# A change to a kernel

A Trainium2 kernel in Tile. Each change is traced through the code before it is run; then its result is given, and at the end why.

## The inputs

From the reference program:

~~~python
D_MODEL = 1024
BATCH = 1
SEQ = 512
DEPTH = 1
N_MEM = 256
M_HEADS = 4
M_HEAD_DIM = 128
M_WIDTH = M_HEADS * M_HEAD_DIM
M_CONV = 4
M_CHUNK = 64
A_HEADS = 8
A_NOPE = 64
A_ROPE = 32
A_QK = A_NOPE + A_ROPE
A_VDIM = 64
A_WIDTH = A_HEADS * A_VDIM
A_Q_RANK = 256
A_KV_RANK = 128
ROPE_THETA = 10000.0
Q_BLOCK = 128
X_HEADS = 4
X_HEAD_DIM = D_MODEL // X_HEADS
N_EXPERTS = 32
TOP_K = 4
D_EXPERT = D_MODEL
SWIGLU_ALPHA = 1.702
SWIGLU_LIMIT = 7.0
MOE_BLOCK = 128
DN_ALPHA = (2.0 * DEPTH) ** 0.25
DN_BETA = (8.0 * DEPTH) ** -0.25
EPS = 1e-5
IN_SPLITS = (A_Q_RANK, A_KV_RANK, A_ROPE, M_WIDTH, M_WIDTH, M_WIDTH, M_HEADS, M_HEADS, D_MODEL, D_MODEL)
IN_OFFSETS = tuple(int(v) for v in np.cumsum(IN_SPLITS)[:-1])
D_IN = int(sum(IN_SPLITS))
kernel_name = 'hybrid_mlstm_mla_gated_moe_deepnorm'
~~~

The reference program's inputs, by name, type and shape:

~~~text
x: float32 [1, 512, 1024]
mem: float32 [1, 256, 1024]
positions: int32 [1, 512]
w_in: float32 [1, 1024, 4008]
b_igate: float32 [1, 4]
b_fgate: float32 [1, 4]
conv_w: float32 [1, 4, 512]
conv_b: float32 [1, 512]
w_mq: float32 [1, 4, 128, 128]
w_mk: float32 [1, 4, 128, 128]
g_mhead: float32 [1, 512]
w_mskip: float32 [1, 512]
g_qlat: float32 [1, 256]
g_kvlat: float32 [1, 128]
w_uq: float32 [1, 256, 768]
w_ukv: float32 [1, 128, 1024]
w_br_m: float32 [1, 512, 1024]
w_br_a: float32 [1, 512, 1024]
w_mix_out: float32 [1, 1024, 1024]
ln1_g: float32 [1, 1024]
ln1_b: float32 [1, 1024]
w_cq: float32 [1, 1024, 1024]
w_ckv: float32 [1, 1024, 2048]
w_co: float32 [1, 1024, 1024]
ln2_g: float32 [1, 1024]
ln2_b: float32 [1, 1024]
w_router: float32 [1, 1024, 32]
b_router: float32 [1, 32]
w_gu: float32 [1, 32, 1024, 2048]
b_gu: float32 [1, 32, 2048]
w_dn: float32 [1, 32, 1024, 1024]
b_dn: float32 [1, 32, 1024]
ln3_g: float32 [1, 1024]
ln3_b: float32 [1, 1024]
~~~

## The kernel

This version passes the check below. Parts that the changes do not touch are left out, as marked.

~~~python
import math
from contextlib import ExitStack
import numpy as np
import concourse.bass as bass
import concourse.tile as tile
from concourse import mybir
from concourse.bass import ts, ds
F32 = mybir.dt.float32
F32R = mybir.dt.float32r
BF = mybir.dt.bfloat16
I32 = mybir.dt.int32
U32 = mybir.dt.uint32
AF = mybir.ActivationFunctionType
OP = mybir.AluOpType
# ... lines 15 to 19 left out
NONE = 8192
CAP = 192
# ... lines 22 to 92 left out
def half(t, n):
    return t[n] if isinstance(t, list) else t[:, ts(n, 512)]
class Trunk:
# ... lines 96 to 98 left out
        self.nlo, self.pool_share = 0, ()
# ... lines 100 to 106 left out
    def split(self, hi, lo, src, lo_eng=None):
        nc = self.nc
        return nc.scalar.copy(hi, src).ins, (lo_eng or nc.vector).tensor_sub(lo, src, hi.bitcast(F32)).ins
    def weight(self, src, shape, raw=None):
        if raw is None:
            raw = self.fetch(src, shape)
        p = self.turn("w")
        hi = p.tile([128] + shape, F32R, name="whi", tag="whi")
        lo = p.tile([128] + shape, F32R, name="wlo", tag="wlo")
        e = self.lo_engine()
        self.split(hi, lo, raw, e)
        return hi, lo
    def weight_small(self, src, shape):
        raw = self.t2("wraw2", shape)
        self.nc.sync.dma_start(raw, src)
        hi, lo = self.rt("ws", "wh2", shape), self.rt("ws", "wl2", shape)
        self.split(hi, lo, raw)
# ... lines 124 to 128 left out
    def ps(self, name, tag="c", dt=F32, shape=(512,)):
        return self.psum.tile([128] + list(shape), dt, name=name, tag=tag, bufs={"tp": 2, "f": 2, "c": 4, "ga": 2, "gb": 2, "y": 2}[tag])
    def mm3(self, out, w, x, start, stop):
        mm = self.nc.tensor.matmul
        mm(out, w[0], x[0], start=start, stop=False)
        mm(out, w[0], x[1], start=False, stop=False)
        mm(out, w[1], x[0], start=False, stop=stop)
    def rstd(self, dst, var, scale=1.0):
        nc = self.nc
        nc.scalar.activation(dst, var, AF.Ln, bias=self.eps[:dst.shape[0]], scale=scale)
        nc.scalar.activation(dst, dst, AF.Exp, scale=-0.5)
    def rstd_col(self, dst, var):
        nc = self.nc
        nc.gpsimd.tensor_scalar(dst, var, EPS, None, op0=OP.add)
        nc.gpsimd.tensor_tensor(dst, dst, self.mhalf, op=OP.pow)
    def rings(self, kind, *pools):
        seq = sorted((i / n, j) for j, (p, n) in enumerate(pools) for i in range(n))
        self.ring[kind] = [[pools[j][0] for _, j in seq], 0]
    def turn(self, kind):
        r = self.ring[kind]
        r[1] += 1
        return r[0][(r[1] - 1) % len(r[0])]
    def fetch(self, src, shape):
        raw = self.turn("r").tile([128] + shape, F32, name="raw", tag="raw")
        self.nc.sync.dma_start(raw, src)
# ... lines 154 to 160 stand in the diff
        nc.gpsimd.dma_start(self.cols, a["cols"])
        self.eps = p.tile([128, 1], F32, name="eps")
        nc.vector.memset(self.eps, EPS)
        self.mhalf = p.tile([128, 1], F32, name="mhalf")
        nc.gpsimd.memset(self.mhalf, -0.5)
        ij = p.tile([128, 128], F32, name="ij")
        nc.gpsimd.iota(ij, pattern=[[1, 128]], base=0, channel_multiplier=-1, allow_small_or_imprecise_dtypes=True)
        self.ident = p.tile([128, 128], F32, name="ident")
        nc.vector.tensor_scalar(self.ident, ij, 0.0, None, op0=OP.is_equal)
        self.identr = p.tile([128, 128], F32R, name="identr")
        nc.vector.tensor_scalar(self.identr, ij, 0.0, None, op0=OP.is_equal)
# ... lines 172 to 174 left out
        nc.vector.tensor_scalar(self.onesr, ij, 0.0, 1.0, op0=OP.mult, op1=OP.add)
        self.cen = p.tile([128, 128], F32, name="cen")
        nc.vector.tensor_scalar(self.cen, self.ident, 1.0 / 128, None, op0=OP.subtract)
# ... lines 178 to 180 left out
    def load_xT(self):
        nc, a = self.nc, self.a
        self.xT = []
        p = self.turn("w")
        raw = self.turn("r").tile([128, 8, 128], F32, name="raw", tag="raw")
        wh, wl = [p.tile([128, 8, 128], F32R, name=n, tag=n) for n in ("whi", "wlo")]
        self.w0 = wh, wl
        for k in range(8):
            if k % self.W0 == 0:
                c = slice(k, k + self.W0)
                nc.sync.dma_start(raw[:, c], a["wt"][0][:, c])
            xr = self.t2("xraw")
            nc.sync.dma_start(xr, a["xT"][k * 128:(k + 1) * 128, :])
            if k % self.W0 == 0:
                self.split(wh[:, c], wl[:, c], raw[:, c])
            hi, lo = self.rt("xT", "xTh"), self.rt("xT", "xTl")
            self.split(hi, lo, xr)
            self.xT.append((hi, lo))
    def proj_tile(self, i, name):
        w = self.weight(self.a["wt"][i], [8, 128]) if i else self.w0
# ... lines 201 to 220 left out
    def small_tile(self):
# ... lines 222 to 245 left out
        pp = [self.rows.tile([128, 768], F32, name=f"pp{i}", tag="row") for i in range(2)]
# ... lines 247 to 274 left out
        self.sel = p.tile([36, 4, 128], F32, name="sel")
        nc.gpsimd.memset(self.sel, 1.0)
        for r in (0, 32):
            t = self.sel[r:r + 4]
            nc.gpsimd.affine_select(t, t, pattern=[[1, 4], [0, 128]], compare_op=OP.is_equal, fill=0.0,
                                    base=0, channel_multiplier=-1)
# ... lines 281 to 316 left out
    def mlstm_head(self, h):
# ... lines 318 to 337 left out
        for j in range(4):
# ... lines 339 to 346 left out
            nc.gpsimd.affine_select(dt[:, :128], dt[:, :128], pattern=[[1, 128]], compare_op=OP.is_ge, fill=0.0,
                                    base=0, channel_multiplier=-1)
# ... lines 349 to 400 left out
        for tiles, c0, n in (((5, 6), 28, 256), ((7,), 30, 128)):
# ... lines 402 to 446 left out
    def mla_pair(self, g):
# ... lines 448 to 454 left out
        for par in range(2):
# ... lines 456 to 474 left out
            for b in range(4):
# ... lines 476 to 483 left out
                pt = self.ps("pt", "tp")
                for kb in range(b + 1):
                    nc.tensor.transpose(pt[:, ts(kb, 128)], p[:, ts(kb, 128)], self.ident)
                src = pt.rearrange("p (k q) -> p k q", q=128)
# ... lines 488 to 510 left out
        for _ in range(self.FILL[at]):
# ... lines 512 to 547 left out
    def project_tok(self, lhs, wsrc, place, bank="c", mid=lambda: None):
        ws = []
        for k in range(8):
# ... lines 551 to 554 left out
            raw = self.fetch(wsrc[k], [1024])
# ... lines 556 to 574 left out
    def layer_norm(self, z, out, gb, add=None):
# ... lines 576 to 588 left out
    def transpose_tok(self, x, b, xT):
        nc = self.nc
        for g in range(2):
            pt = self.ps("pt", "tp")
# ... lines 593 to 597 left out
    def mixer(self):
# ... lines 599 to 603 left out
        with ExitStack() as es:
            E = es.enter_context
            self.pA = E(tc.tile_pool(name="pA", bufs=1, side="right"))
            self.rows = E(tc.tile_pool(name="rows", bufs=2, side="right"))
            self.pg = E(tc.tile_pool(name="pg", bufs=1, side="right"))
# ... lines 609 to 636 left out
    def memory_early(self):
# ... lines 638 to 643 left out
        for k in range(4):
            raw = self.t2("mraw", [2, 256])
# ... lines 646 to 658 left out
    def memory_kv(self):
        nc, tc, a = self.nc, self.tc, self.a
        memT = []
        for k in range(4):
            raw = self.t2("mraw", [2, 256])
# ... lines 664 to 668 left out
        for i in range(4):
            raw = self.t2("kraw", [2, 256])
# ... lines 671 to 688 left out
    def cross(self, K, V):
        nc, tc, a = self.nc, self.tc, self.a
        oT = []
        for h in range(4):
            q = []
            for i in range(2):
                w = self.weight(a["wcq"][2 * h + i], [8, 128])
                o = self.ps("cq", "f")
                for t in range(2):
                    c = ts(t, 256)
                    for k in range(8):
                        self.mm3(o[:, c], (w[0][:, k], w[1][:, k]), (self.x1T[k][0][:, c], self.x1T[k][1][:, c]), k == 0, k == 7)
                hi, lo = self.rt("cq", "cqh"), self.rt("cq", "cql")
                self.split(hi, lo, o)
                q.append((hi, lo))
            pT = [(self.rt("cq", "cph"), self.rt("cq", "cpl")) for _ in range(2)]
            for b in range(4):
                s = self.ps("cs")
                for i in range(2):
                    self.mm3(s[:, :256], (q[i][0][:, ts(b, 128)], q[i][1][:, ts(b, 128)]), K[2 * h + i], i == 0, i == 1)
                p = self.softmax(s, 256, 1.0 / 16)
                pt = self.ps("cpt", "tp")
                for j in range(2):
                    nc.tensor.transpose(pt[:, ts(j, 128)], p[:, ts(j, 128)], self.ident)
                for j in range(2):
                    self.split(pT[j][0][:, ts(b, 128)], pT[j][1][:, ts(b, 128)], pt[:, ts(j, 128)])
            for i in range(2):
                o = self.ps("co")
                n, c = divmod(2 * h + i, 4)
                for j in range(2):
                    v = V[j, n]
                    self.mm3(o, (v[0][:, ts(c, 128)], v[1][:, ts(c, 128)]), pT[j], j == 0, j == 1)
                hi, lo = self.rt("mix", "oh"), self.rt("mix", "ol")
                self.split(hi, lo, o)
                oT.append((hi, lo))
        return oT
    def dense(self):
        nc, tc, a = self.nc, self.tc, self.a
        with ExitStack() as es:
            E = es.enter_context
            self.base = E(tc.tile_pool(name="base", bufs=1, side="right"))
            self.pt2 = E(tc.tile_pool(name="t2", bufs=8, side="right"))
            self.tags(self.base, xT=16)
            self.tags(self.pt2, t2=8)
            self.mixer()
# ... lines 734 to 739 stand in the diff
            self.mix = [self.gated(m) for m in range(8)]
            gb = self.gains("ln1")
            x1d = self.dram.tile([512, 1024], F32, name="x1d")
            self.x1T = [(self.rt("xT", "x1h"), self.rt("xT", "x1l")) for _ in range(8)]
            def xtile(src, b):
                t = self.pb.tile([128, 1024], F32, name="x1", tag="x1", bufs=2)
                nc.gpsimd.dma_start(t, src[ts(b, 128), :])
                return t
            def residual(t, po):
                for n in range(2):
                    nc.vector.scalar_tensor_tensor(half(t, n), half(t, n), ALPHA, po[n], op0=OP.mult, op1=OP.add)
            done = []
            def turn():
                while done:
                    self.transpose_tok(*done.pop(0), self.x1T)
            for b, po in self.project_tok(self.mix, a["wmix"], [None] * 3 + ["y"] * 4 + ["t2"], mid=turn):
# ... lines 756 to 759 left out
                done.append((t, b))
            turn()
            kv = self.memory_kv()
            oT = self.cross(*kv)
            gb = self.gains("ln2")
            self.router_init()
            def finish():
                while done:
                    b, t = done.pop(0)
# ... lines 769 to 775 stand in the diff
                for n in range(2):
                    nc.gpsimd.dma_start(t[n], x1d[ts(b, 128), ts(n, 512)])
                residual(t, po)
                self.layer_norm(t, t, gb)
                for n in range(2):
# ... lines 781 to 787 stand in the diff
        nc.gpsimd.dma_start(self.wr, a["wr"])
        self.br = p.tile([128, 32], F32, name="br")
        nc.gpsimd.dma_start(self.br, a["br"].to_broadcast([128, 32]))
        self.io32 = p.tile([128, 32], F32, name="io32")
        nc.gpsimd.iota(self.io32, pattern=[[1, 32]], base=0, channel_multiplier=0, allow_small_or_imprecise_dtypes=True)
        io = self.t2("placesf", [CAP])
        nc.gpsimd.iota(io, pattern=[[1, CAP]], base=1, channel_multiplier=0, allow_small_or_imprecise_dtypes=True)
        self.places = p.tile([128, CAP], BF, name="places")
        nc.vector.tensor_copy(self.places, io)
        self.tri = p.tile([128, 128], BF, name="tri")
        nc.vector.tensor_scalar(self.tri, self.ij, 0.0, None, op0=OP.is_gt)
        self.onesb = p.tile([128, 128], BF, name="onesb")
        nc.vector.memset(self.onesb, 1.0)
        self.M = p.tile([128, 4, 32], BF, name="M")
        self.pm = p.tile([128, 4, 32], F32, name="pm")
        self.VT = p.tile([128, 4, 32, 8], BF, name="VT")
        self.G = p.tile([128, 4, 32], F32, name="G")
# ... lines 805 to 819 stand in the diff
        for g in range(2):
            pt = self.ps("pt", "tp")
            for j in range(4):
                nc.tensor.transpose(pt[:, ts(j, 128)], half(x2, g)[:, ts(j, 128)], self.ident)
            nc.scalar.copy(xt[g].rearrange("p k t -> p (k t)"), pt)
        o = self.ps("lg", "tp")
# ... lines 826 to 829 left out
        mx = st.tile([128, 8], F32, name="mx", tag="mx")
        nc.vector.max(mx, lg[:, 0])
        ix = st.tile([128, 8], U32, name="ix", tag="ix")
        nc.vector.max_index(ix, mx, lg[:, 0])
        ixf = st.tile([128, 4], F32, name="ixf", tag="ixf")
        nc.vector.tensor_copy(ixf, ix[:, :4])
        eq = st.tile([128, 32, 4], F32, name="eq", tag="eq", bufs=2)
        nc.vector.tensor_tensor(eq, self.io32[:, :, None].to_broadcast([128, 32, 4]),
                                ixf[:, None, :].to_broadcast([128, 32, 4]), op=OP.is_equal)
        M = self.M[:, b]
        with nc.allow_low_precision(reason="0 or 1"):
            nc.vector.reduce_sum(M, eq, axis=AX.X)
        pp = self.ps("pp", "tp")
# ... lines 843 to 845 left out
        nc.vector.scalar_tensor_tensor(self.pm[:, b], pp[:, :32], 1.0, M, op0=OP.add, op1=OP.mult)
        g = st.tile([128, 8], F32, name="g", tag="g")
        nc.vector.tensor_scalar(g[:, 4:5], mx[:, 0:1], -1.0, None, op0=OP.mult)
        nc.scalar.activation(g[:, 0:4], mx[:, 0:4], AF.Exp, bias=g[:, 4:5], accum_out=g[:, 5:6])
        nc.scalar.activation(lg[:, 1], lg[:, 0], AF.Exp, bias=g[:, 4:5])
        nc.vector.reciprocal(g[:, 6:7], g[:, 5:6])
        nc.vector.scalar_tensor_tensor(self.G[:, b], lg[:, 1], g[:, 6:7], M, op0=OP.mult, op1=OP.mult)
        self.gate_parts(self.VT[:, b, :, 2:5], self.G[:, b], 32)
# ... lines 854 to 860 left out
    def router_end(self):
        nc, p = self.nc, self.route
        pc = self.ps("pc", "tp")
        for b in range(4):
            nc.tensor.matmul(pc[:, :32], self.onesb, self.M[:, b], start=b == 0, stop=b == 3)
        self.countf = p.tile([128, 32], F32, name="countf")
        nc.vector.tensor_copy(self.countf, pc[:, :32])
        self.count = p.tile([1, 32], I32, name="count")
        nc.vector.tensor_copy(self.count, pc[0:1, :32])
        self.most = p.tile([1, 1], I32, name="most")
        m = p.tile([1, 1], F32, name="mostf")
        nc.vector.reduce_max(m, pc[0:1, :32], axis=AX.X)
        nc.vector.tensor_copy(self.most, m)
    def one_hots(self, e, pool):
        oh = pool.tile([128, 4, CAP], BF, name="oh", tag="oh", bufs=1)
        for b in range(4):
            self.nc.gpsimd.tensor_scalar(oh[:, b], self.places, self.pm[:, b, e:e + 1], None, op0=OP.is_equal)
        return oh
# ... lines 879 to 903 stand in the diff
            self.bdn = self.weight_32(a["bdn"])
        pt = self.ps("pgt", "tp")
        nc.tensor.transpose(pt[:32, :128], self.G[:, b], self.ident)
        gh, gl = self.rt("cq", "gth", [128]), self.rt("cq", "gtl", [128])
        self.split(gh[:32], gl[:32], pt[:32, :128])
        for n in range(2):
            o = self.ps("pbd", "f")
            self.mm3(o, (gh[:32], gl[:32]), (self.bdn[n][0][:32], self.bdn[n][1][:32]), True, True)
            nc.vector.scalar_tensor_tensor(half(x2, n), half(x2, n), ALPHA, o, op0=OP.mult, op1=OP.add)
            nc.sync.dma_start(self.based[ts(b, 128), ts(n, 512)], half(x2, n))
    def weight_32(self, src):
        res = []
        for n in range(2):
            raw = self.t2("bdnraw")
            self.nc.gpsimd.dma_start(raw[:32], src[:, ts(n, 512)])
            hi, lo = self.rt("cq", "bdnh"), self.rt("cq", "bdnl")
            self.split(hi[:32], lo[:32], raw[:32])
            res.append((hi, lo))
        return res
    def x_tiles(self, xg, x=None, part=(0, 1)):
        nc = self.nc
        x = x or self.mx.tile([128, 8, 2, 128], F32R, name="xe", tag="xe", bufs=self.XB)
        for g in part:
            self.turn4(x[:, 4 * g:4 * g + 4], xg[:, ts(g, 512)], "xt")
        return x
    def turn4(self, out, src, name):
        pt = self.ps(name, "tp")
        for j in range(4):
            self.nc.tensor.transpose(pt[:, ts(j, 128)], src[:, ts(j, 128)], self.ident)
        self.split(out[:, :, 0], out[:, :, 1], pt.rearrange("p (k t) -> p k t", t=128))
    def swiglu(self, pg, pl, g, l):
        nc = self.nc
        nc.vector.tensor_scalar(g, pg, 7.0, None, op0=OP.min)
        a = nc.scalar.activation(g, g, AF.Gelu_apprx_sigmoid)
# ... lines 938 to 974 stand in the diff
        r = slice(64 * half, 64 * half + 64)
        for j in range(n):
            nc.tensor.transpose(pt[:, ts(j, 64)], src[:, ts(j, 128)], self.ident[r, r])
        v = pt[:, :n * 64].rearrange("p (k t) -> p k t", t=64)
        self.split(out[:, :, 0:64], out[:, :, 64:128], v)
# ... lines 980 to 1007 stand in the diff
        self.more = m = {"x": p.tile([128, 8, 128], F32R, name="mrx", bufs=1),
                         "h": [p.tile([128, 4, 128], F32R, name=f"mrh{i}", bufs=1) for i in range(2)],
                         "xg": p.tile([64, 1024], F32, name="mrxg", bufs=1)}
        nc.gpsimd.memset(m["xg"], 0.0)
        order = [(x, part, k) for e in range(33) for x, parts in ((e, (0, 1)), (e - 1, (2,))) if 0 <= x < 32
                 for part in parts for k in range(8)]
        start = {key[:2]: i for i, key in enumerate(order) if key[2] == 0}
        raws, ready_w = {}, {}
        self.nfetch = self.nsplit = 0
        def fetch_to(cnt):
            while self.nfetch < min(cnt, len(order)):
                e, part, k = key = order[self.nfetch]
# ... lines 1020 to 1059 stand in the diff
            split_to(self.at + self.lead.pop(0))
        def weights(e, part):
            return lambda k: ready_w[e, part, k]
        def routing(e):
            route[e] = self.route_expert(e, self.mx, self.oh, self.SL)
# ... lines 1065 to 1126 stand in the diff
        rv = nc.values_load(self.most[0:1, 0:1], min_val=0, max_val=512)
        with tc.If(rv > CAP):
            big = p.tile([128, 4, 4, 32], F32, name="ovb", tag="hx", bufs=self.HB)
            s = p.tile([128, 16, 32], F32, name="ovs", tag="hx", bufs=self.HB)
            block, place, t, pos = [big[:, i] for i in range(4)]
            ext, first, last, c = s[:, 0], s[:, 1], s[:, 2], s[:, 3]
            pp = [s[:, 4 + 2 * i:6 + 2 * i].rearrange("p a b -> p (a b)") for i in range(2)]
            nc.vector.tensor_scalar(ext, self.countf, float(CAP), None, op0=OP.is_gt)
            for lim in (CAP + 128.0, CAP + 256.0):
# ... lines 1136 to 1145 left out
            nc.vector.tensor_copy(last, pp[k][:, 32:])
            nc.vector.tensor_sub(first, last, ext)
            nc.vector.tensor_scalar(pos, self.pm, 1.0, None, op0=OP.subtract)
            nc.vector.tensor_scalar(block, pos, float(CAP), None, op0=OP.is_ge)
            nc.vector.tensor_scalar(place, pos, CAP + 128.0, None, op0=OP.is_ge)
            nc.vector.tensor_scalar(t, pos, CAP + 256.0, None, op0=OP.is_ge)
            nc.vector.tensor_add(place, place, t)
            nc.vector.tensor_add(t, place, block)
            nc.vector.scalar_tensor_tensor(place, place, -128.0, pos, op0=OP.mult, op1=OP.add)
            nc.vector.tensor_scalar(place, place, 1.0 - CAP, None, op0=OP.add)
            nc.vector.tensor_add(t, t, first[:, None, :].to_broadcast([128, 4, 32]))
            nc.vector.tensor_mul(block, block, t)
            n = s[:, 8, 0:1]
            nc.vector.tensor_copy(n, last[:, 31:32])
            ni = p.tile([1, 1], I32, name="ovn", tag="ixx", bufs=5)
            nc.vector.tensor_copy(ni, n[0:1])
            total = nc.values_load(ni[0:1, 0:1], min_val=0, max_val=15)
# ... lines 1163 to 1167 left out
                w = self.wraw.tile([128, 1024], F32, name="raw", tag="raw")
                nc.sync.dma_start(w, src.rearrange("o p n -> (o p) n"))
                return w
            def turn(src, out):
                pt = self.ps("ot", "tp")
                for j in range(4):
                    nc.tensor.transpose(pt[:, ts(j, 128)], src[:, ts(j, 128)], self.ident)
                nc.vector.tensor_copy(out.rearrange("p k t -> p (k t)"), pt)
            with tc.For_i(0, total, 1):
                nc.vector.tensor_scalar(ctr, ctr, 1.0, None, op0=OP.add)
                r = s[:, 9]
                nc.vector.tensor_scalar(t, block, ctr, None, op0=OP.is_equal)
                for i, src in enumerate((place, self.G)):
                    nc.vector.tensor_mul(pos, t, src)
                    nc.vector.reduce_sum(r[:, 4 * i:4 * i + 4], pos, axis=AX.X)
                vt = p.tile([128, 4, 8], BF, name="ovt", tag="ovt", bufs=1)
                nc.vector.tensor_copy(vt, self.VT[:, :, 0, :])
                self.gate_parts(vt[:, :, 2:5], r[:, 4:8], 4)
                nc.vector.tensor_scalar(c, first, ctr, None, op0=OP.is_lt)
                nc.vector.tensor_scalar(ext, last, ctr, None, op0=OP.is_ge)
                nc.vector.tensor_mul(c, c, ext)
                nc.vector.tensor_mul(c, c, self.io32)
                nc.vector.reduce_sum(s[:, 8, 2:3], c, axis=AX.X)
                ei = p.tile([1, 1], I32, name="ove", tag="ixx", bufs=5)
                nc.vector.tensor_copy(ei, s[0:1, 8, 2:3])
                reg = nc.sync.value_load(ei[0:1, 0:1], min_val=0, max_val=31)
                o = self.ps("osl", "tp")
                oh = p.tile([128, 4, CAP], BF, name="ooh", tag="oh", bufs=1)
                for b in range(4):
                    nc.gpsimd.tensor_scalar(oh[:, b, :128], self.places[:, :128], r[:, b:b + 1], None, op0=OP.is_equal)
                    nc.tensor.matmul(o[:, 0:8], oh[:, b, :128], vt[:, b, :], start=b == 0, stop=b == 3)
                ix, gate = self.slot(o[:, 0:8], p, "m")
                self.gather(self.xg, ix)
                xh = p.tile([128, 2, 8, 128], F32, name="oxh", tag="xe", bufs=self.XB)
                x, h = xh[:, 0], xh[:, 1]
                for g in range(2):
                    turn(self.xg[:, ts(g, 512)], x[:, 4 * g:4 * g + 4])
                for half in range(2):
                    ps = [self.ps("ogu", "ga") for _ in range(2)]
                    for n in range(2):
                        bg = p.tile([1, 512], F32, name="obg", tag="ml", bufs=self.SB["ml"])
                        cc = half * 1024 + n * 512
                        nc.sync.dma_start(bg, a["bgu"][ds(reg, 1), cc:cc + 512])
                        nc.tensor.matmul(ps[n], ones, bg, start=True, stop=False)
                    for k in range(8):
# ... lines 1213 to 1219 stand in the diff
                    for n in range(2):
                        nc.tensor.matmul(py[n], h[:, k], w[:, ts(n, 512)], start=k == 0, stop=k == 7)
                y = p.tile([128, 1024], F32, name="oy", tag="ysb", bufs=self.YB)
                for n in range(2):
                    nc.scalar.mul(y[:, ts(n, 512)], py[n], gate)
                self.scatter(y, ix)
    def finish(self):
        nc, tc, a = self.nc, self.tc, self.a
        with tc.tile_pool(name="fin", bufs=1, reuse_waits="tile") as p:
            self.pb = p
            out = [p.tile([128, 1024], F32, name="fo", tag="fo", bufs=4) for _ in range(4)]
            gb = self.gains("ln3", nc.sync)
            for b in range(4):
                z = p.tile([128, 1024], F32, name="fz", tag="fz", bufs=4)
                nc.sync.dma_start(z, self.based[ts(b, 128), :])
# ... lines 1235 to 1239 left out
    def build(self):
        nc, tc, a = self.nc, self.tc, self.a
        with ExitStack() as es:
            E = es.enter_context
            self.const = E(tc.tile_pool(name="const", bufs=1))
            self.pst = E(tc.tile_pool(name="pst", bufs=4))
            self.dram = E(tc.tile_pool(name="dram", bufs=1, space=bass.MemoryType.DRAM))
            self.x2d = self.dram.tile([512, 1024], F32, name="x2d")
            self.based = self.dram.tile([512, 1024], F32, name="based")
            self.constants()
            with ExitStack() as e2:
# ... lines 1251 to 1256 left out
                with tc.tile_pool(name="psum", bufs=6, space=PSUM) as self.psum:
                    self.dense()
                wraw2 = E2(tc.tile_pool(name="wraw2", bufs=self.NRAW, side="right", reuse_waits="tile"))
                whl2 = E2(tc.tile_pool(name="whl2", bufs=self.NHL, side="right", reuse_waits="tile"))
                self.mx = E2(tc.tile_pool(name="mx", bufs=2, side="right", reuse_waits="tile"))
                self.rings("r", (wraw2, self.NRAW), (wraw, 3))
                self.rings("w", (whl, 3), (whl2, self.NHL))
                with tc.tile_pool(name="psum2", bufs=2, space=PSUM, reuse_waits="tile") as self.psum:
# ... lines 1265 to 1278 left out
~~~

## The check

Each version is built for the chip and then run in the instruction-level simulator with its race detector on. The run must end, and the outputs must be finite and agree with the reference within bounds. A version can fail by a data race, a semaphore race, a deadlock, NaN or inf, wrong values, a read of memory that it has not written, or a refusal by the build. The simulator fills memory that was never written with NaN and refuses most reads of bytes that still belong to an earlier tile. Tile gives a tile its slot at its first write; tiles of one tag take their slots in the order in which the code first writes them, while other ready work may be reordered; a deadlock over slots is found when the kernel is built. The race detector takes semaphore waits and drains, with what follows from them, as order. Queue order serves between TensorE's matmuls and transposes, except in the row-tile case below; on another engine it does not order a compute instruction's write after an earlier compute instruction's read, whatever the distance. It also counts as data races, when nothing orders them, two engines on one PSUM bank and 32-partition quadrant, reads included; two matmuls from different row tiles of one tiling mode into one bank and quadrant; and two Pool instructions in which different Q7 cores both read or both write the same 16 partitions, the cores being counted from each operand's start partition. A wait on an engine's compute instruction covers its earlier compute instructions. Most reads of SBUF or PSUM bytes last written under another tensor's name are refused, padding included.

## Change 1, to the kernel above

~~~diff
--- before.py
+++ after.py
@@ -154,7 +154,7 @@
         return raw
     def lo_engine(self):
         self.nlo += 1
-        return self.nc.gpsimd if self.nlo % self.POOL_MOD in self.pool_share else self.nc.vector
+        return self.nc.gpsimd if self.nlo in self.pool_share else self.nc.vector
     def constants(self):
         nc, p, a = self.nc, self.const, self.a
         self.cols = p.tile([128, 40], F32, name="cols")
@@ -734,6 +734,7 @@
             self.route = self.es_left.enter_context(tc.tile_pool(name="route", bufs=1, reuse_waits="tile"))
             self.xg = self.route.tile([128, 1024], F32, name="xg")
             nc.gpsimd.memset(self.xg, 0.0)
+            self.xs = self.xg[:, 0:512]
             self.pb = E(tc.tile_pool(name="pb", bufs=1, side="right", reuse_waits="tile"))
             self.tags(self.pb, y=16, mix=16, cq=9)
             self.reload_y()
@@ -769,7 +770,7 @@
                     self.router_block(b, t)
                     if b == 3:
                         self.first = self.route_expert(0, self.route, self.one_hots(0, self.route))
-                        self.gather(self.xg, self.first[0][0])
+                        self.router_end()
                     self.base_block(b, t)
             for b, po in self.project_tok(oT, a["wco"], [None] * 3 + ["xT"] * 4 + ["y"], "f", finish):
                 t = [self.pb.tile([128, 512], F32, name="x2", tag="y", bufs=16) for _ in range(2)]
@@ -781,7 +782,6 @@
                     (nc.sync if b == 3 else nc.gpsimd).dma_start(self.x2d[ts(b, 128), ts(n, 512)], t[n])
                 done.append((b, t))
             finish()
-            self.router_end()
     def router_init(self):
         nc, p, a = self.nc, self.route, self.a
         self.wr = p.tile([128, 8, 32], F32, name="wr")
@@ -805,15 +805,25 @@
         nc.gpsimd.memset(self.VT, 0.0)
         pid = p.tile([128, 1], F32, name="pid")
         nc.gpsimd.iota(pid, pattern=[[0, 1]], base=0, channel_multiplier=1, allow_small_or_imprecise_dtypes=True)
+        pid2 = p.tile([128, 1], F32, name="pid2")
+        nc.gpsimd.iota(pid2, pattern=[[0, 1]], base=0, channel_multiplier=2, allow_small_or_imprecise_dtypes=True)
+        self.offs = p.tile([128, 1], F32, name="offs")
+        nc.gpsimd.memset(self.offs[0:64], 2.0 * NONE)
+        nc.gpsimd.memset(self.offs[64:128], 2.0 * NONE + 1)
         for b in range(4):
             nc.gpsimd.tensor_copy(self.VT[:, b, :, 0], pid.to_broadcast([128, 32]))
             nc.gpsimd.memset(self.VT[:, b, :, 1], 128.0 * b - NONE)
-        self.esel = p.tile([128, 32], F32R, name="esel")
+            nc.gpsimd.tensor_copy(self.VT[:, b, :, 5], pid2.to_broadcast([128, 32]))
+            nc.gpsimd.memset(self.VT[:, b, :, 6], 2 * (128.0 * b - NONE))
+        self.esel = p.tile([128, 2, 32], F32R, name="esel")
         e = p.tile([128, 32], F32, name="eself")
         for i in range(4):
             nc.gpsimd.iota(e[32 * i:32 * i + 32], pattern=[[1, 32]], base=0, channel_multiplier=-1,
                            allow_small_or_imprecise_dtypes=True)
-        nc.vector.tensor_scalar(self.esel, e, 0.0, None, op0=OP.is_equal)
+        for j in range(2):
+            nc.vector.tensor_scalar(self.esel[:, j], e, 0.0, None, op0=OP.is_equal)
+        for r, j in ((slice(0, 64), 1), (slice(64, 128), 0)):
+            nc.vector.memset(self.esel[r, j].bitcast(F32), 0.0)
     def router_block(self, b, x2):
         nc, st = self.nc, self.pst
         xt = [self.t2("x2T", [4, 128]) for _ in range(2)]
@@ -879,25 +889,44 @@
     def route_expert(self, e, pool, oh, bank="tp"):
         nc = self.nc
         o = self.ps("sl", bank)
-        for n, c in ((128, 0), (CAP - 128, 128)):
+        for n, c in ((128, 0), (CAP - 128, 16)):
             for b in range(4):
-                nc.tensor.matmul(o[:n, c:c + 8], oh[:, b, c:c + n], self.VT[:, b, e, :], start=b == 0, stop=b == 3)
-        return [self.slot(o[:n, c:c + 8], pool, t) for n, c, t in ((128, 0, "m"), (CAP - 128, 128, "x"))]
+                nc.tensor.matmul(o[:n, c:c + 8], oh[:, b, 128 * (c > 0):128 * (c > 0) + n], self.VT[:, b, e, :],
+                                 start=b == 0, stop=b == 3)
+        for b in range(4):
+            for r in (slice(0, 64), slice(64, 128)):
+                nc.tensor.matmul(o[r, 8:16], oh[:, b, 0:64], self.VT[:, b, e, :], start=b == 0, stop=b == 3)
+        return self.slot(o[:, 0:8], pool, "m"), self.slot(o[:CAP - 128, 16:24], pool, "x"), self.slot(o[:, 8:16], pool, "s")
     def slot(self, o, pool, t):
         nc, n = self.nc, o.shape[0]
         ix = pool.tile([128, 1], I32, name="ix" + t, tag="ix" + t, bufs=1 if pool is self.route else 5)[:n]
-        nc.vector.tensor_scalar(ix, o[:, 0:1], o[:, 1:2], float(NONE), op0=OP.add, op1=OP.add)
+        if t == "s":
+            nc.vector.tensor_scalar(ix, o[:, 5:6], o[:, 6:7], self.offs, op0=OP.add, op1=OP.add)
+        else:
+            nc.vector.tensor_scalar(ix, o[:, 0:1], o[:, 1:2], float(NONE), op0=OP.add, op1=OP.add)
         g = pool.tile([128, 1], F32, name="g" + t, tag="g" + t, bufs=1 if pool is self.route else 5)[:n]
         nc.vector.reduce_sum(g, o[:, 2:5], axis=AX.X)
         return ix, g
-    def gather(self, xg, ix):
+    def cond(self, c, *engines):
+        return self.nc.values_load(c[0:1, 0:1], engines=engines, min_val=0, max_val=512,
+                                   skip_runtime_bounds_check_because="a count of the 512 tokens")
+    def gather_expert(self, count, route):
+        with self.tc.If(self.cond(count, mybir.EngineType.Pool) < 65) as s:
+            self.gather(self.xs, route[2][0], True)
+        with s.Else():
+            self.gather(self.xg, route[0][0])
+    def rows_of(self, t, halves):
+        return (t.rearrange("t (h c) -> (t h) c", h=2), 1023) if halves else (t, 511)
+    def gather(self, xg, ix, halves=False):
+        src, last = self.rows_of(self.x2d, halves)
         return self.nc.gpsimd.indirect_dma_start(
-            out=xg, out_offset=None, in_=self.x2d, in_offset=bass.IndirectOffsetOnAxis(ap=ix[:, 0:1], axis=0),
-            bounds_check=511, oob_is_err=False).ins
-    def scatter(self, y, ix):
+            out=xg, out_offset=None, in_=src, in_offset=bass.IndirectOffsetOnAxis(ap=ix[:, 0:1], axis=0),
+            bounds_check=last, oob_is_err=False).ins
+    def scatter(self, y, ix, halves=False):
+        dst, last = self.rows_of(self.based, halves)
         self.nc.gpsimd.indirect_dma_start(
-            out=self.based, out_offset=bass.IndirectOffsetOnAxis(ap=ix[:, 0:1], axis=0), in_=y, in_offset=None,
-            bounds_check=511, oob_is_err=False, compute_op=OP.add)
+            out=dst, out_offset=bass.IndirectOffsetOnAxis(ap=ix[:, 0:1], axis=0), in_=y, in_offset=None,
+            bounds_check=last, oob_is_err=False, compute_op=OP.add)
     def base_block(self, b, x2):
         nc, a = self.nc, self.a
         if b == 0:
@@ -938,37 +967,77 @@
         nc.vector.tensor_scalar(l, pl, 7.0, -7.0, op0=OP.min, op1=OP.max)
         v = nc.vector.scalar_tensor_tensor(l, l, 1.0, g, op0=OP.add, op1=OP.mult)
         return a.ins, v.ins
-    def hidden_units(self, p):
+    def hidden_units(self, rv, p, more):
+        tc = self.tc
         g, l = [self.mx.tile([128, 512], F32, name=n, tag=n, bufs=self.SB[n]) for n in ("mg", "ml")]
-        self.swiglu(*p, g, l)
+        with tc.If(rv < 65) as s:
+            self.swiglu(p[0][0:64], p[0][64:128], g[:64], l[:64])
+        with s.Else():
+            self.swiglu(*p, g, l)
+            with tc.If(rv > 128):
+                self.more_swiglu(*more, g)
         return l
-    def hidden(self, h):
-        out = self.mx.tile([128, 4, 2, 128], F32R, name="hx", tag="hx", bufs=self.HB)
-        self.turn4(out, h, "ht")
-        return out
-    def products(self, rv, p, lhs, more, pm, ws, bias=None, pack=None):
+    def hidden(self, rv, units):
+        nc = self.nc
+        out = [self.mx.tile([128, 4, 2, 128], F32R, name="hx", tag="hx", bufs=self.HB) for _ in units]
+        whole = [self.mx.tile([128, 4, 64], F32, name="hs", tag="hs", bufs=self.HB) for _ in units]
+        with self.tc.If(rv < 65) as s:
+            for t, u in zip(whole, units):
+                pt = self.ps("hts", "tp")
+                for j in range(4):
+                    nc.tensor.transpose(pt[:, ts(j, 64)], u[:64, ts(j, 128)], self.ident[:64, :64])
+                nc.scalar.copy(t.rearrange("p k t -> p (k t)"), pt[:, :256])
+        with s.Else():
+            for t, u in zip(out, units):
+                self.turn4(t, u, "ht")
+        return out, whole
+    def tokens(self, rv):
+        nc = self.nc
+        out = self.mx.tile([128, 8, 2, 128], F32R, name="xe", tag="xe", bufs=self.XB)
+        whole = self.mx.tile([128, 8, 64], F32, name="xw", tag="xw", bufs=self.XB)
+        with self.tc.If(rv < 65) as s:
+            pt = self.ps("xts", "tp")
+            for j in range(4):
+                nc.tensor.transpose(pt[:, ts(j, 128)], self.xs[:, ts(j, 128)], self.ident)
+            nc.scalar.copy(whole.rearrange("p (h g) t -> p h g t", h=2), pt.rearrange("p (g h t) -> p h g t", g=4, h=2))
+        with s.Else():
+            self.x_tiles(self.xg, out)
+        return out, whole
+    def products(self, rv, p, lhs, small, more, pm, ws, bias=None, pack=None):
         nc, tc = self.nc, self.tc
+        mm = nc.tensor.matmul
+        if bias:
+            sel, row, w = self.esel, bias[0], bias[1]
         def first():
             for k in range(8):
                 for n in range(2):
                     if k == 0 and bias:
-                        nc.tensor.matmul(p[n], bias[0].to_broadcast([64, 128]), bias[1][n], start=True, stop=False)
-                    self.mm3(p[n], (lhs(k)[:, 0], lhs(k)[:, 1]), [w[:, ts(n, 512)] for w in ws(k)],
+                        mm(p[n], sel[:, n, row:row + 1].to_broadcast([128, 128]), w, start=True, stop=False)
+                    self.mm3(p[n], (lhs(k)[:, 0], lhs(k)[:, 1]), [w[:, ts(n, 512)] for w in ws(k)[:2]],
                              k == 0 and not bias, k == 7)
-        with tc.If(rv > 128) as c:
-            if pack and bias:
-                pack()
-            first()
-            if pack and not bias:
-                pack()
+        with tc.If(rv < 65) as s:
+            for n in range(2 if bias else 0):
+                mm(p[0][64 * n:64 * n + 64], sel[:, n, row:row + 1].bitcast(F32).to_broadcast([128, 64]), w.bitcast(F32),
+                   start=True, stop=False)
             for k in range(8):
                 for n in range(2):
-                    nc.tensor.matmul(pm[n], more(k), ws(k)[0][:, ts(n, 512)], start=k == 0, stop=False)
-                    if k == 0 and bias:
-                        nc.tensor.matmul(pm[n][:64], bias[0].to_broadcast([64, 64]), bias[1][n], start=False, stop=False)
-                    nc.tensor.matmul(pm[n], more(k), ws(k)[1][:, ts(n, 512)], start=False, stop=k == 7)
-        with c.Else():
-            first()
+                    mm(p[0][64 * n:64 * n + 64], small(k), ws(k)[2][:, ts(n, 512)], start=k == 0 and not bias, stop=k == 7)
+        with s.Else():
+            with tc.If(rv > 128) as c:
+                if pack and bias:
+                    pack()
+                first()
+                if pack and not bias:
+                    pack()
+                for k in range(8):
+                    for n in range(2):
+                        mm(pm[n], more(k), ws(k)[0][:, ts(n, 512)], start=k == 0, stop=False)
+                        if k == 0 and bias:
+                            mm(pm[n][0:64], sel[:, n, row:row + 1].bitcast(F32).to_broadcast([128, 64]), w.bitcast(F32),
+                               start=False, stop=False)
+                        mm(pm[n], more(k), ws(k)[1][:, ts(n, 512)], start=False, stop=k == 7)
+            with c.Else():
+                first()
     def pack(self, out, src, n, half=0):
         nc = self.nc
         pt = self.ps("mt", "tp")
@@ -980,28 +1049,26 @@
     def fold(self, t, p):
         self.nc.scalar.copy(t, p[64:128])
         self.nc.vector.tensor_add(t, t, p[0:64])
-    def more_swiglu(self, p, l, i):
-        g = self.mx.tile([128, 512], F32, name="mg", tag="mg", bufs=self.SB["mg"])[64 * i:64 * i + 64]
+    def more_swiglu(self, p, l, i, g):
+        g = g[64 * i:64 * i + 64]
         for t, q in ((g, p[0]), (l, p[1])):
             self.fold(t, q)
         self.swiglu(g, l, g, l)
-    def more_down(self, p, route):
-        nc = self.nc
-        y = self.mx.tile([128, 1024], F32, name="ysb", tag="ysb", bufs=self.YB)[:64]
+    def more_down(self, p, route, y):
+        nc = self.nc
         for n in range(2):
             self.fold(y[:, ts(n, 512)], p[n])
             nc.scalar.mul(y[:, ts(n, 512)], y[:, ts(n, 512)], route[1])
         self.scatter(y, route[0])
-    POOL_MOD, SHARE = 24, (4, 12, 20)
-    NRAW, NHL, PRE = 8, 9, 8
+    NRAW, NHL, PRE = 14, 5, 8
     XB, HB, SB, YB = 1, 2, {"mg": 1, "ml": 2}, 1
     def experts(self):
         nc, tc, a = self.nc, self.tc, self.a
         p = self.mx
-        raw = self.turn("r").tile([128, 1024], F32, name="bguraw", tag="raw")
+        raw = self.turn("r").tile([128, 2, 512], F32, name="bguraw", tag="raw")
         for i in range(4):
-            nc.sync.dma_start(raw[32 * i:32 * i + 32], a["bgu"][:, ts(i // 2, 1024)])
-        self.bgu = p.tile([128, 1024], F32R, name="bgu", bufs=1)
+            nc.sync.dma_start(raw[32 * i:32 * i + 32], a["bgu"].rearrange("e (h j c) -> e h j c", h=2, j=2)[:, :, i // 2])
+        self.bgu = p.tile([128, 2, 512], F32R, name="bgu", bufs=1)
         nc.scalar.copy(self.bgu, raw)
         for r in (slice(32, 64), slice(96, 128)):
             nc.vector.tensor_sub(self.bgu[r], raw[r], self.bgu[r].bitcast(F32))
@@ -1020,40 +1087,48 @@
                 raws[key] = self.fetch(a["wdn"][e, k] if part == 2 else a["wgu"][e, part, k], [1024])
                 self.nfetch += 1
         def split_to(cnt):
-            while self.nsplit < min(cnt, len(order)):
-                fetch_to(self.nsplit + self.NRAW)
-                key = order[self.nsplit]
-                ready_w[key] = self.weight(None, [1024], raws.pop(key))
-                self.nsplit += 1
+            cnt = min(cnt, len(order))
+            fetch_to(cnt)
+            while self.nsplit < cnt:
+                e = order[self.nsplit][0]
+                some = []
+                while self.nsplit < cnt and order[self.nsplit][0] == e:
+                    some.append(order[self.nsplit])
+                    self.nsplit += 1
+                for key in some:
+                    q = self.turn("w")
+                    ready_w[key] = [q.tile([128, 1024], F32R, name=n, tag=n) for n in ("whi", "wlo")] + [raws.pop(key)]
+                with tc.If(rv[e][1] > 64):
+                    for key in some:
+                        self.split(*ready_w[key])
         def number(e):
             c = self.mx.tile([1, 1], I32, name="number", tag="number", bufs=4)
             nc.gpsimd.tensor_copy(c, self.count[0:1, e:e + 1])
             return c
-        def cond(c, *engines):
-            return nc.values_load(c[0:1, 0:1], engines=engines, min_val=0, max_val=512,
-                                  skip_runtime_bounds_check_because="a count of the 512 tokens")
+        cond = self.cond
         PE, DVE, ACT, POOL = (mybir.EngineType.PE, mybir.EngineType.DVE, mybir.EngineType.Activation, mybir.EngineType.Pool)
-        self.pool_share, self.nlo = self.SHARE, 0
         def more_gather(c, r):
             with tc.If(cond(c, POOL) > 128):
                 self.gather(m["xg"], r[1][0])
+        def conds(c):
+            return cond(c, PE, DVE, ACT), cond(c, DVE, ACT), cond(c, DVE, ACT, POOL)
         count = number(0)
+        self.gather_expert(count, self.first)
         more_gather(count, self.first)
         route = self.first
-        x = self.x_tiles(self.xg)
+        rv, route, h, lm, count = {0: conds(count)}, {0: route}, {}, {}, {0: count, 1: number(1)}
+        x, xw = self.tokens(rv[0][0])
         split_to(self.PRE)
-        fetch_to(self.PRE + self.NRAW)
+        fetch_to(self.RAW)
         def bias(e, half):
-            r = slice(64 * half, 64 * half + 64)
-            return self.esel[r, e:e + 1], [self.bgu[r, ts(n, 512)] for n in range(2)]
-        def conds(c):
-            return cond(c, PE), cond(c, DVE, ACT), cond(c, PE, DVE, ACT), cond(c, DVE, ACT, POOL)
-        def run(e, part, rv, *args, **kw):
+            return e, self.bgu[:, half]
+        def run(e, part, *args, **kw):
             at = start[e, part] + 8
             split_to(at)
-            self.products(rv, *args, **kw)
+            self.products(rv[e][0], *args, **kw)
             for k in range(8):
                 del ready_w[e, part, k]
+            fetch_to(at + self.RAW)
             self.at, self.lead = at, list(self.LEAD[part])
             ahead()
         def ahead():
@@ -1065,62 +1140,59 @@
             if e < 31:
                 count[e + 1] = number(e + 1)
                 self.oh = self.one_hots(e + 1, self.mx)
-        rv, route, h, lm, count = {0: conds(count)}, {0: route}, {}, {}, {0: count, 1: number(1)}
         self.oh = self.one_hots(1, self.mx)
         with tc.manual_schedule(engines={getattr(mybir.EngineType, n) for n in self.MANUAL}):
             routing(1)
-            self.gather(self.xg, route[1][0][0])
+            self.gather_expert(count[1], route[1])
             for e in range(33):
                 f = e - 1
                 if e < 32:
                     pa, pma, pb, pmb = [[self.ps("gu", t) for _ in range(2)] for t in ("ga", "y", "gb", "ga")]
-                    xk, mk = lambda k: x[:, k], lambda k: m["x"][:, k]
-                    run(e, 0, rv[e][2], pa, xk, mk, pma, weights(e, 0), bias(e, 0), lambda: self.pack(m["x"], m["xg"], 8))
+                    xk, xs, mk = lambda k: x[:, k], lambda k: xw[:, k], lambda k: m["x"][:, k]
+                    run(e, 0, pa, xk, xs, mk, pma, weights(e, 0), bias(e, 0), lambda: self.pack(m["x"], m["xg"], 8))
                 if e < 31:
+                    rv[e + 1] = conds(count[e + 1])
                     more_gather(count[e + 1], route[e + 1])
-                if e < 30 and self.RT == 0:
+                if e < 30:
                     routing(e + 2)
                 if e < 32:
-                    ua = self.hidden_units(pa)
-                if e < 30 and self.RT == 1:
-                    routing(e + 2)
-                if e < 32:
-                    with tc.If(rv[e][1] > 128):
-                        lm[e] = self.mx.tile([128, 512], F32, name="lm", tag="lm", bufs=2)
-                        self.more_swiglu(pma, lm[e][:64], 0)
+                    lm[e] = self.mx.tile([128, 512], F32, name="lm", tag="lm", bufs=2)
+                    ua = self.hidden_units(rv[e][1], pa, (pma, lm[e][:64], 0))
                     ahead()
-                    run(e, 1, rv[e][0], pb, xk, mk, pmb, weights(e, 1), bias(e, 1))
+                    run(e, 1, pb, xk, xs, mk, pmb, weights(e, 1), bias(e, 1))
                 if e < 31:
-                    rv[e + 1] = conds(count[e + 1])
-                    x = self.x_tiles(self.xg)
+                    x, xw = self.tokens(rv[e + 1][0])
                 if e < 30:
-                    self.gather(self.xg, route[e + 2][0][0])
+                    self.gather_expert(count[e + 2], route[e + 2])
                 if e < 32:
                     ahead()
-                    ub = self.hidden_units(pb)
-                    ahead()
-                    with tc.If(rv[e][1] > 128):
-                        self.more_swiglu(pmb, lm[e][64:], 1)
+                    ub = self.hidden_units(rv[e][1], pb, (pmb, lm[e][64:], 1))
                     ahead()
                 if 0 < e < 33:
                     p, pd = [[self.ps("y", t) for _ in range(2)] for t in ("y", "gb")]
-                    run(f, 2, rv[f][2], p, lambda k: h[f, k // 4][:, k % 4], lambda k: m["h"][k // 4][:, k % 4], pd,
-                        weights(f, 2), pack=lambda: [self.pack(m["h"][n], lm[f][64 * n:64 * n + 64], 4, n) for n in range(2)])
+                    run(f, 2, p, lambda k: h[f][0][k // 4][:, k % 4], lambda k: h[f][1][k // 4][:, k % 4],
+                        lambda k: m["h"][k // 4][:, k % 4], pd, weights(f, 2),
+                        pack=lambda: [self.pack(m["h"][n], lm[f][64 * n:64 * n + 64], 4, n) for n in range(2)])
                 if e < 32:
-                    h[e, 0], h[e, 1] = self.hidden(ua), self.hidden(ub)
+                    h[e] = self.hidden(rv[e][0], (ua, ub))
                 if 0 < e < 33:
                     ahead()
                     y = self.mx.tile([128, 1024], F32, name="ysb", tag="ysb", bufs=self.YB)
-                    for n in range(2):
-                        nc.scalar.mul(y[:, ts(n, 512)], p[n], route[f][0][1])
-                    self.scatter(y, route[f][0][0])
+                    with tc.If(rv[f][2] < 65) as s:
+                        nc.scalar.mul(y[:, :512], p[0], route[f][2][1])
+                        self.scatter(y[:, :512], route[f][2][0], True)
+                    with s.Else():
+                        for n in range(2):
+                            nc.scalar.mul(y[:, ts(n, 512)], p[n], route[f][0][1])
+                        self.scatter(y, route[f][0][0])
+                        with tc.If(rv[f][2] > 128):
+                            self.more_down(pd, route[f][1], y[:64])
                     ahead()
-                    with tc.If(rv[f][3] > 128):
-                        self.more_down(pd, route[f][1])
         self.overflow()
-    SL, RT = "tp", 0
+    SL = "tp"
     MANUAL = "PE", "DVE", "Activation", "Pool"
-    LEAD = (12, 12), (8, 8, 8, 9), (5, 5, 8)
+    LEAD = (8, 8), (8, 8, 8), (5, 5, 8)
+    RAW = 17
     def overflow(self):
         nc, tc, a = self.nc, self.tc, self.a
         p = self.mx
@@ -1213,7 +1285,9 @@
                         w = slab(a["wgu"][ds(reg, 1), half, k])
                         for n in range(2):
                             nc.tensor.matmul(ps[n], x[:, k], w[:, ts(n, 512)], start=False, stop=k == 7)
-                    turn(self.hidden_units(ps), h[:, 4 * half:4 * half + 4])
+                    g, l = [p.tile([128, 512], F32, name="o" + n, tag=n, bufs=self.SB[n]) for n in ("mg", "ml")]
+                    self.swiglu(*ps, g, l)
+                    turn(l, h[:, 4 * half:4 * half + 4])
                 py = [self.ps("oy", "y") for _ in range(2)]
                 for k in range(8):
                     w = slab(a["wdn"][ds(reg, 1), k])
~~~

### Trace

1. Hunks in order.
- `lo_engine`: drops `POOL_MOD`; `pool_share` stays `()`, so VectorE always.
- `self.xs` is a view of `xg[:, 0:512]`.
- `finish`: the first gather leaves; `router_end` moves under `b == 3`.
- `router_init`: `pid2`, `offs`, `VT` columns 5 and 6, `esel` as [128, 2, 32] F32R with two memsets through a F32 view.
- `route_expert`: three groups in one PSUM tile, columns 0:8, 16:24, 8:16; `slot` kind "s"; `gather_expert`; half rows, bound 1023.
- `hidden_units`, `hidden`, `tokens`, `products`: a branch `rv < 65`; new tags "hs", "xw"; tiles made outside the `If`, written inside.
- `more_swiglu` and `more_down` take `g` and `y`; `NRAW, NHL = 14, 5`; `bgu` as [128, 2, 512].
- `split_to`: `whi`, `wlo` split under `If(rv[e][1] > 64)`; `raw` kept as third operand; `RAW = 17`, new `LEAD`.
- Main loop and `overflow` follow the new signatures.

2. Index arithmetic of slot "s". For token 128b+p, column 5 gives 2p and column 6 gives 2(128b − 8192); `offs` adds 16384 or 16385, giving row 2t or 2t+1 of the `(t h)` view. Token 511 gives 1022 and 1023, inside `bounds_check=last`. An empty place gives 16384, skipped. Are the bf16 values exact? 2p ≤ 254 fits 8 bits; 256b − 16384 = −256(64 − b) is exact. The pointer scalars are `o[:, 6:7]` and `self.offs`, both fp32; one lies in PSUM, one in SBUF, and the Trainium skill does not say whether that pair is refused.

3. Zero regions in `route_expert`. Columns 0:8 finish over b = 0..3 before `start` on 16:24 clears the bits; only bits go, data stay. Columns 8:16 interleave two groups, partitions 0:64 and 64:128, each with `start=b == 0`. The Trainium skill, "PSUM — Partial Sum Buffer", limits the clear to the quadrants written, and matmuls run in program order, so neither group wipes the other. Both use all 128 rows: column tiles, not row tiles. The same holds for `p[0][64 * n:64 * n + 64]` in `products`, where the two bias matmuls start quadrants 0-1 and 2-3.

4. Bias. Partitions 0-31 and 32-63 of `bgu` hold j = 0 (hi, lo), 64-127 hold j = 1; the free index is the half. Column h·1024 + j·512 + c matches `cc = half * 1024 + n * 512` in `overflow`. `esel[:, 0]` is zero on 64:128 and `esel[:, 1]` zero on 0:64, so `sel[:, n, row]` sums hi and lo of part n. The values agree.

5. Dtype of the `esel` writer. `nc.vector.memset(self.esel[r, j].bitcast(F32), 0.0)` writes float32 into bytes that `first()` then reads as F32R in `mm(p[n], sel[:, n, row:row + 1]..., w, ...)`. In the passing code every printed F32R matmul operand is written with F32R output: `identr`, `esel`, `hi`, `lo`, `bgu`; the F32 view is used only to read. In the printed code this is the first write of such an operand through a F32 view. Whether the build demands a rounding writer, the Trainium skill does not say; the suspicion stays open.

6. Small path layout. `xs` row p < 64 holds the first half of place p, row 64+p the second. Transpose j gives columns (h, t); `whole` index h·4+g is feature block h·512 + g·128, as the weights need. `swiglu(p[0][0:64], p[0][64:128], g[:64], l[:64])` shifts partitions with a single PSUM input each; the last op has `l` and `g` both at partition 0. The down result `p[0]` has halves on 0:64 and 64:128, scaled by `gs` and scattered by `ixs`. Rows of `xg` not gathered hold the memset zeros or older finite values.

7. `more_swiglu` on the shared `g`. With i = 1 it overwrites `g[64:128]` on ScalarE after VectorE's `scalar_tensor_tensor` read it; Tile tracks that within one tile. `more_down` overwrites `y[:64]` after the scatter read it, also tracked. `lm[e][64:]` and `g[64:128]` start in the same quadrant, closing that operand rule.

8. Raw slots. The ring has 14 + 3 = 17 slots and now a raw lives until its `products` block. `fetch_to(17)` writes raws 0..16, with `bguraw` freed by its copy and the `tensor_sub` calls that read it. `run(0,0)` reads 0..7, then `fetch_to(25)`: 17..24 take those slots. `ahead` does `split_to(8 + 8)`. `run(0,1)` at 16 fetches to 33. At e = 1: (1,0) is 16..23, (1,1) 24..31, (0,2) 32..39; `run(1,0)` at 24 fetches to 41, so 24..40 are live, 17. The ring order follows creation order, so each new raw needs the raw 17 places back, whose readers are traced earlier. The count closes.

9. `whi`/`wlo` slots: 3 + 5 = 8. `split_to(8)` makes 0..7. After `run(0,0)`, leads of 8 reach 16: eight new pairs, all readers of 0..7 traced before. Part 1 leads 8, 8, 8 pop in `run` and two `ahead` calls; part 2 pops 5, 5, 8 three times; part 0 twice. No list runs dry and no lead exceeds 8. At e = 0 `run(0,1)` splits keys 16..23 of expert 1; `rv[1]` is set earlier in that trip. At e = 32 only part 2 runs.

10. PSUM tags. `pa` and `pmb` share "ga" (2 slots), `pma` and `p` share "y", `pb` and `pd` share "gb". `pma` is now read inside `hidden_units`, `pmb` first written in `run(e, 1)` after `pa` is read; `pd` follows the read of `pb`. `pd` is read in the final `If`, before the next `pb`; `p` is read there before the next `pma`. No cycle shows.

11. Tiles written in one branch only. `whi`, `wlo`, `xe`, `xw`, `hx`, `hs`, `p[1]` are read only under the same condition as their write: `> 64` against the Else of `< 65`. `rv[e][1]` covers DVE and ACT, which are all that `split` and `swiglu` use; `rv[e][0]` adds PE. With a mean of 64 tokens per expert, both branches run. `more["h"]` and `more["x"]` are packed and read within one block.

12. `router_end` now takes a "tp" tile before `base_block`'s; `M[:, 3]` is written in `router_block(3)` before it. The gather of expert 0 moves to `experts`, still after all `x2d` stores.

13. Space. Per partition, raw grows 6 × 4 KiB = 24 KiB; `whl2` shrinks 4 × 8 KiB = 32 KiB; "xw" adds 2 KiB, "hs" 2 × 1 KiB. Net −4 KiB in the experts phase. The route pool gains 128 B of `esel` and three or four small tiles, alive during `dense`; that total cannot be formed.

14. Weighing. Values, slots and accumulation groups close. The riskiest new access is the interleaved accumulation into `o[r, 8:16]` and `p[0][64 * n:64 * n + 64]`, closed by `start=b == 0` and `start=True` on disjoint quadrants. What stays open sits at build time: the F32-view memset of `esel` feeding a F32R matmul, and the mixed pointer scalars. No printed line shows either to be refused, and no fault is certain. The forecast is a pass, with a build refusal the nearest alternative.

Verdict before the run: it passes the check (chance of passing: 46 in 100).

### Result

The version passed the check. It also gave the right result on a Trainium2 chip.

## Why change 1 passed

A near version deadlocked:

~~~text
DeadlockException: Deadlock detected!
Tile mg_6472 (needed by I-6471, BassTileConditionalBlock from kernel.py::978) is waiting for a slot of tag 'mg' (without tag= or offset=, a tile's tag is its name) of pool 'mx' (bufs=1); all of that tag's slots are held by mg_6460.
If the tiles on a line above must be live at the same time, raise bufs= for their tag or give some of them another tag.
  line 1350, in kernel: with tile.TileContext(nc) as tc:
~~~

From that version to this one:

~~~diff
--- before.py
+++ after.py
@@ -772,5 +772,4 @@
                         self.first = self.route_expert(0, self.route, self.one_hots(0, self.route))
                         self.router_end()
-                        self.gather_expert(self.count[0:1, 0:1], self.first)
                     self.base_block(b, t)
             for b, po in self.project_tok(oT, a["wco"], [None] * 3 + ["xT"] * 4 + ["y"], "f", finish):
@@ -977,5 +976,5 @@
             self.swiglu(*p, g, l)
             with tc.If(rv > 128):
-                self.more_swiglu(*more)
+                self.more_swiglu(*more, g)
         return l
     def hidden(self, rv, units):
@@ -1051,12 +1050,11 @@
         self.nc.scalar.copy(t, p[64:128])
         self.nc.vector.tensor_add(t, t, p[0:64])
-    def more_swiglu(self, p, l, i):
-        g = self.mx.tile([128, 512], F32, name="mg", tag="mg", bufs=self.SB["mg"])[64 * i:64 * i + 64]
+    def more_swiglu(self, p, l, i, g):
+        g = g[64 * i:64 * i + 64]
         for t, q in ((g, p[0]), (l, p[1])):
             self.fold(t, q)
         self.swiglu(g, l, g, l)
-    def more_down(self, p, route):
-        nc = self.nc
-        y = self.mx.tile([128, 1024], F32, name="ysb", tag="ysb", bufs=self.YB)[:64]
+    def more_down(self, p, route, y):
+        nc = self.nc
         for n in range(2):
             self.fold(y[:, ts(n, 512)], p[n])
@@ -1116,4 +1114,5 @@
             return cond(c, PE, DVE, ACT), cond(c, DVE, ACT), cond(c, DVE, ACT, POOL)
         count = number(0)
+        self.gather_expert(count, self.first)
         more_gather(count, self.first)
         route = self.first
@@ -1188,5 +1187,5 @@
                         self.scatter(y, route[f][0][0])
                         with tc.If(rv[f][2] > 128):
-                            self.more_down(pd, route[f][1])
+                            self.more_down(pd, route[f][1], y[:64])
                     ahead()
         self.overflow()
~~~

The tightest place is the one-slot tags used inside the new nested conditionals. `SB = {"mg": 1, "ml": 2}` and `YB = 1` give "mg" and "ysb" a single slot. `hidden_units` makes `g` before `with tc.If(rv < 65) as s:`, and the extra-token work now sits inside the Else of that block.

Tile schedules an `If` with its Else as one unit. The message shows the result: a tile made inside is "needed by I-6471, BassTileConditionalBlock", while the slot is "held by mg_6460". Line 978 is the inner `with tc.If(rv > 128):`. The holder is the outer `g`, which the enclosing If and Else use, so it cannot be freed before they end. In the near version `more_swiglu` still made its own "mg" tile, so the block needed two slots of a tag with `bufs=1`. The rule comes from the message and `SB`.

The passing version closes this with `self.more_swiglu(*more, g)` and `g = g[64 * i:64 * i + 64]`, so only one "mg" tile is live. `self.more_down(pd, route[f][1], y[:64])` removes the same pattern for "ysb"; a deadlock there is not run.

The original kernel also allocated "mg" in `more_swiglu`. There the call stood in its own `with tc.If(rv[e][1] > 128):` after `hidden_units` had finished with `g`, so the slot was already free.

The trace in hindsight. The last sentence of step 11 is false for `m["x"]`: it is packed in the block of `run(e, 0, ...)`, and `run(e, 1, ...)`, which has no `pack`, reads it again in a later block through `mk`. Both blocks stand under the same expert's count above 128, so this does no harm. Steps 3, 8, 9 and 10 carried the pass: quadrant-disjoint groups, 17 raw slots, 8 `whi`/`wlo` pairs, PSUM tags. Step 7 came closest to the real risk but checked only read-then-write order on the shared `g` and `y` and the start quadrants of `lm[e][64:]` and `g[64:128]`. It never counted "mg" and "ysb" slots inside the nested blocks; the "mg" count is what the near version broke.

The build accepted both open doubts, the F32-view memset of `esel` (step 5) and the PSUM-plus-SBUF pointer scalars (step 2), and the chip result was right. Step 8 assumed the left-out pool `wraw` has 3 buffers, from `(wraw, 3)`. Step 12 rests on printed lines: `router_block` writes `self.M[:, b]` with `reduce_sum`, and `finish` calls it before `router_end`.

To carry over. When a helper that allocates a tile moves inside an `If` or `Else` that already uses a tile of the same tag, count that tag's tiles live across the whole block against its `bufs`. With one slot, held across the block, the inner code has to reuse the outer tile or take a tile of another tag.
